# A change to a kernel

A Trainium2 kernel in raw Bass. Each change is traced through the code before it is run; then its result is given, and at the end why.

## The inputs

From the reference program:

~~~python
D_MODEL = 1024
BATCH = 1
SEQ = 256
DEPTH = 2
N_MIXERS = 2
MIX_WIDTH = 2 * D_MODEL
EPS = 1e-6
MEM_LEN = 256
MEM_HEADS = 4
MEM_WIDTH = MIX_WIDTH // 4
MEM_HEAD_DIM = MEM_WIDTH // MEM_HEADS
SSD_HEAD_DIM = 64
SSD_INNER = MIX_WIDTH - MEM_WIDTH
SSD_HEADS = SSD_INNER // SSD_HEAD_DIM
SSD_GROUPS = 4
SSD_HEADS_PER_GROUP = SSD_HEADS // SSD_GROUPS
SSD_STATE = 128
SSD_CONV = 4
SSD_CHUNK = 128
SSD_CONV_DIM = SSD_INNER + 2 * SSD_GROUPS * SSD_STATE
SSD_IN = SSD_INNER + SSD_CONV_DIM + SSD_HEADS + MEM_WIDTH
SB_HEAD_DIM = 128
SB_WIDTH = MIX_WIDTH - MEM_WIDTH
SB_HEADS = SB_WIDTH // SB_HEAD_DIM
SB_BLOCK = 128
SB_IN = 3 * SB_WIDTH + MEM_WIDTH
FFN_HIDDEN = ((-(-8 * D_MODEL // 3) + 255) // 256) * 256
N_SSD_LAYERS = (DEPTH + 1) // 2
N_SB_LAYERS = DEPTH // 2
kernel_name = "hybrid_ssd_stickbreak_memxattn_trunk"
~~~

The reference program's inputs, by name, type and shape:

~~~text
x: float32 [1, 256, 1024]
mem: float32 [1, 256, 1024]
mix_norm_g: float32 [2, 1024]
ffn_norm_g: float32 [2, 1024]
mem_norm_g: float32 [1024]
mem_w_kv: float32 [2, 1024, 1024]
mem_q_norm_g: float32 [2, 128]
mem_k_norm_g: float32 [2, 128]
ssd_w_in: float32 [1, 1024, 4632]
ssd_conv_w: float32 [1, 4, 2560]
ssd_conv_b: float32 [1, 2560]
ssd_dt_bias: float32 [1, 24]
ssd_a_log: float32 [1, 24]
ssd_d: float32 [1, 24]
ssd_norm_g: float32 [1, 1536]
ssd_w_out: float32 [1, 2048, 1024]
sb_w_in: float32 [1, 1024, 5120]
sb_q_norm_g: float32 [1, 128]
sb_k_norm_g: float32 [1, 128]
sb_w_out: float32 [1, 2048, 1024]
ffn_w_gate_up: float32 [2, 1024, 5632]
ffn_w_down: float32 [2, 2816, 1024]
~~~

## The kernel

This version passes the check below. Parts that the changes do not touch are left out, as marked.

~~~python
from contextlib import ExitStack
import concourse.bass as bass
from concourse import mybir
P = 128
SEQ, D, MEM = 256, 1024, 256
TOK = SEQ // P
KT = D // P
MIX = 2 * D
MEM_W = MIX // 4
MEM_HEADS = 4
INNER = MIX - MEM_W
GROUPS, STATE, HP = 4, 128, 64
HEADS = INNER // HP
HPG = HEADS // GROUPS
GW = INNER // GROUPS
CONV = 4
CONV_DIM = INNER + 2 * GROUPS * STATE
SB_HEADS = INNER // P
FFN = ((-(-8 * D // 3) + 255) // 256) * 256
EPS = 1e-6
FT = CONV_DIM // P
MT = MIX // P
HT = FFN // P
SCALE = float(P) ** -0.5
RING = 4
COLS = 512
UNIT_KT = 4
QM0 = INNER + CONV_DIM
DTQ = (HEADS + MEM_W) // 2
XB = INNER
# ... lines 31 to 37 left out
FFN_BLOCKS = FFN // 256
OUT0_ROWS = [12, 14, 0, 2, 4, 6, 8, 10]
OUT1_ROWS = [0, 2, 4, 6, 8, 10, 12, 14]
DOWN_ROWS = list(range(0, HT, 2))
# ... lines 42 to 49 left out
UNITS = U_DOWN1 + len(DOWN_ROWS)
U_SEG = 17
# ... lines 52 to 59 left out
PLAN = {u: [] for u in range(-1, UNITS)}
def _plan():
    def at(u, *steps):
        PLAN[u] += steps
    def block_end(name):
        names = [n for n, _, _ in IN0]
        if name in names:
            return U_IN0 + 2 * names.index(name) + 1
        return U_IN1 + 2 * [n for n, _, _ in IN1].index(name) + 1
    def input_transposes(u, p):
        at(u, *[("xT", p, t, h) for t in range(TOK) for h in range(2)])
# ... lines 71 to 95 left out
    at(17, ("xsn", 2, 0), ("xsn", 2, 1))
    at(17, ("hT", "km0", 0), ("hT", "km0", 1))
    gc = [(g, c) for g in range(GROUPS) for c in range(TOK)]
    for i in range(len(gc) + 2):
        if 1 <= i <= len(gc):
            at(U_SEG + i, ("seg", *gc[i - 1]))
        if i >= 2:
            g, c = gc[i - 2]
            at(U_SEG + i, ("yd", g, c))
            at(U_SEG + i, ("yo", g) if c else ("st", g))
    at(21, ("hT", "km1", 0), ("hT", "km1", 1))
    def memory_attention(l, u_scores, u_p0, u_o0, u_p1, u_o1):
        for u, (hp, t) in zip(u_scores, [(0, 0), (0, 1), (1, 0), (1, 1)]):
            at(u, ("sc", l, hp, t))
        at(u_p0, ("pT", l, 0), ("pT", l, 1))
        at(u_o0, ("mo", l, 0))
        at(u_p1, ("pT", l, 2), ("pT", l, 3))
        at(u_o1, ("mo", l, 1))
    at(26, ("gate", 0))
    memory_attention(0, (22, 23, 24, 25), 26, 27, 27, 27)
    at(27, ("gate", 1))
    at(28, *[("yT", j) for j in range(3)])
    at(29, *[("yT", j) for j in range(3, 6)])
    input_transposes(U_FFN0 - 1, 1)
    for l, u in ((0, U_FFN0), (1, U_FFN1)):
        for j in range(FFN_BLOCKS):
            at(u + 2 * j + 2, ("ffnT", l, j))
    input_transposes(U_IN1 - 1, 2)
    for n in ("qm1", "k0", "k1", "k2", "q0", "q1", "q2"):
        at(block_end(n) + 2, ("hT", n, 0), ("hT", n, 1))
    u = block_end("v0") + 1
    late = []
    for p in range(SB_HEADS // 2):
        a, b = 2 * p, 2 * p + 1
        at(u, ("z", a), ("z", b))
        at(u + 1, ("C", a), ("C", b))
        late += [(u + 2, ("O", a), ("O", b))]
        u += 2
    for step in late:
        at(*step)
    e = block_end("q2")
    memory_attention(1, (e, e, e + 2, e + 2), e + 4, e + 6, e + 7, e + 8)
    input_transposes(U_FFN1 - 1, 3)
_plan()
NO_BANK = ("gate", "silu", "seg")
USES = {s: i for i, s in enumerate(s for u in sorted(PLAN) for s in PLAN[u] if s[0] not in NO_BANK)}
NAT = {"qm0": ("hT", "qm0", 1), "B": ("xb", 0, 1), "C": ("xb", 1, 1), "xs0": ("xb", 2, 1),
       "xs1": ("xb", 3, 1), "xs2": ("xb", 4, 1), "km0": ("hT", "km0", 1), "km1": ("hT", "km1", 1)}
NAT.update({n: ("hT", n, 1) for n in ("qm1", "k0", "k1", "k2", "q0", "q1", "q2")})
NAT_ORDER = list(NAT)
HEAD_NORMS = [n for n in NAT_ORDER if n[0] in "kq"]
CONV_TILES = [12, 16, 0, 4, 8]
def trunk(nc, x, mem, mix_norm_g, ffn_norm_g, mem_norm_g, mem_w_kv, mem_q_norm_g, mem_k_norm_g,
          ssd_w_in, ssd_conv_w, ssd_conv_b, ssd_dt_bias, ssd_a_log, ssd_d, ssd_norm_g, ssd_w_out,
          sb_w_in, sb_q_norm_g, sb_k_norm_g, sb_w_out, ffn_w_gate_up, ffn_w_down, out):
    F, R, I32 = mybir.dt.float32, mybir.dt.float32r, mybir.dt.int32
    ACT, ALU, AX = mybir.ActivationFunctionType, mybir.AluOpType, mybir.AxisListType
    ctx = ExitStack()
    with ctx:
        def sb(name, shape, dt=F):
            return ctx.enter_context(nc.sbuf_tensor(name, shape, dt))
        def under(specs):
            guards = [nc.sbuf_tensor(*s) for s in specs]
            made = [g.__enter__() for g in guards]
            for g in reversed(guards):
                g.__exit__(None, None, None)
            return made
        UW = UNIT_KT * COLS
# ... lines 164 to 168 left out
        xr = sb("xr", [P, TOK, D])
# ... lines 170 to 176 left out
        ones = sb("ones", [P, P])
        ROWS_A, ROWS_B = 80 + 20 + 8, 16 + 12 + 6
        vrow = sb("vrow", [P, 3, P])
# ... lines 180 to 184 left out
        def cols(n):
            taken[0] += n
            return small[:, taken[0] - n:taken[0]]
        bias_b, alog_b, d_b = cols(HEADS), cols(HEADS), cols(HEADS)
# ... lines 189 to 203 left out
        bcT, xsT, bn, gm, xpad, xdte, seg = under(
            [("bcT", [P, 8, SEQ], F), ("xsT", [P, 4, SEQ], F), ("bn", [P, 4, P], F),
             ("gm", [P, GROUPS, 2, P], F), ("xpad", [P, 2, HPG, P], F), ("xdte", [P, GW], F),
             ("seg", [P, 2, HPG, P], F)])
        oT_hi0 = sb("oT_hi0", [P, MT, SEQ], R)
        oT_lo0 = sb("oT_lo0", [P, MT, SEQ], R)
# ... lines 210 to 218 left out
        memn = zs[:, :, 0:D]
# ... lines 220 to 224 left out
        def qmT(l, h):
            return qmT0[:, h:h + 2, :] if l == 0 else hg[h // 2][:].rearrange("p (a b) t -> p a (b t)", a=2)
        acc = [[ctx.enter_context(nc.psum_tensor(f"acc{i}{j}", [P, COLS], F)) for j in range(2)]
               for i in range(2)]
        bank = [ctx.enter_context(nc.psum_tensor(f"bank{i}", [P, COLS], F)) for i in range(4)]
        cs_rows = nc.dram_tensor("cs_rows", (TOK * GROUPS, HPG * P), F, kind="Internal").ap()
        sems = {}
        def S(name):
            if name not in sems:
                sems[name] = ctx.enter_context(nc.semaphore(name))
            return sems[name]
# ... lines 236 to 240 left out
        bank_read = [S(f"bank_read{i}") for i in range(4)]
        def col_unit(w, c0, width, half):
            rows = w[half * UNIT_KT * P:(half + 1) * UNIT_KT * P, c0:c0 + width]
            return rows.rearrange("(t p) n -> p t n", p=P)
        def gate_up_unit(l, j, half):
            return [col_unit(ffn_w_gate_up[l], g * FFN + j * 256, 256, half) for g in range(2)]
        def row_unit(w, kt):
            return w[kt * P:(kt + 2) * P, :].rearrange("(t p) n -> p t n", p=P)
        SRC = []
# ... lines 250 to 259 left out
        LANDED = []
        for u, (src, _) in enumerate(SRC):
            LANDED.append((LANDED[u - RING] if u >= RING else 0) + 16 * (2 if isinstance(src, list) else 1))
        ENDS = {}
        for i, (name, _, width) in enumerate(IN0):
            ENDS[U_IN0 + 2 * i + 1] = ("block", A_IN0 + i, name, width)
        for i, (name, _, width) in enumerate(IN1):
# ... lines 267 to 277 left out
        def wait_acc(eng, u, j, rows_j=None):
            kind, a = ENDS[u][:2]
            if j == (3 if kind == "rows" else 1):
                eng.wait_ge(unit_used, u + 1)
            else:
                eng.wait_ge(acc_done, done_before[a] + j + 1)
        ROWS_AT = [A_OUT0, A_DOWN0, A_OUT1, A_DOWN1]
        MODE = {}
# ... lines 286 to 294 left out
        def wait_acc_read(eng, a, j):
            eng.wait_ge(acc_free[a % 2], col_free[a] - TOK + j + 1)
        def T(step):
            return bank[USES[step] % 4]
        def wait_full(eng, step):
            eng.wait_ge(bank_full[USES[step] % 4], USES[step] // 4 + 1)
        def wait_read(eng, step):
            eng.wait_ge(bank_read[USES[step] % 4], USES[step] // 4 + 1)
        def filled(step, ins):
            ins.then_inc(bank_full[USES[step] % 4], 1)
        def read(step, ins):
            ins.then_inc(bank_read[USES[step] % 4], 1)
        BLOCK_ACC = {n: A_IN0 + i for i, (n, _, _) in enumerate(IN0)}
        BLOCK_ACC.update({n: A_IN1 + i for i, (n, _, _) in enumerate(IN1)})
        def natb(name):
            return nat[NAT_ORDER.index(name) % 2]
        def each(ap, n):
            return ap.unsqueeze(2).broadcast_to([P, ap.shape[1], n])
        def whole(ap, k):
            return ap.unsqueeze(1).broadcast_to([P, k, ap.shape[1]])
        def heads_of(c, g, n=HPG, first=0):
            at = c * HEADS + g * HPG + first
            return slice(at, at + n)
        def conv_w(j, ft):
            return vcol[:, j * FT + ft:j * FT + ft + 1]
        def conv_b(ft):
            return vcol[:, 80 + ft:81 + ft]
        MIX_G = ROWS_A + ROWS_B
        XT_GAIN = [MIX_G, ROWS_A, MIX_G + KT, ROWS_A + KT, 100]
        NORM_G = ROWS_A + 16
        MQ, MK, SQ_, SK_ = ROWS_A + 28, ROWS_A + 30, ROWS_A + 32, ROWS_A + 33
        def xt_index(step):
            if step[0] == "memT":
                return 4 + 2 * step[1] + step[2]
            _, p, t, h = step
            return (0 if p == 0 else 4 + 4 * p) + 2 * t + h
        SC_ORDER = [(l, hp, t) for l in range(2) for hp in range(2) for t in range(TOK)]
        block = ctx.enter_context(nc.Block())
        @block.sync
        def _(sp):
            def small_loads():
                rows = [(0, 0, ssd_conv_w[0].rearrange("j (f p) -> (j f) p", p=P)),
                        (0, 80, ssd_conv_b[0].rearrange("(f p) -> f p", p=P)),
                        (0, 100, mem_norm_g.rearrange("(f p) -> f p", p=P)),
                        (1, 0, ffn_norm_g.rearrange("l (f p) -> (l f) p", p=P)),
                        (1, 16, ssd_norm_g[0].rearrange("(f p) -> f p", p=P)),
                        (1, 28, mem_q_norm_g), (1, 30, mem_k_norm_g), (1, 32, sb_q_norm_g), (1, 33, sb_k_norm_g)]
                for b, r, v in rows:
                    sp.dma_start(vrow[r:r + v.shape[0], b, :], v).then_inc(S("vectors_landed"), 16)
                for dst, v in ((bias_b, ssd_dt_bias), (alog_b, ssd_a_log), (d_b, ssd_d)):
                    sp.dma_start(dst, v.broadcast_to([P, HEADS])).then_inc(S("head_vectors_landed"), 16)
                for t in range(TOK):
                    sp.dma_start(memn[:, t, :], mem[0, t * P:(t + 1) * P, :]).then_inc(S("mem_landed"), 16)
            def cs_out():
                wait_read(sp, ("csT",))
                sp.dma_start(cs_rows.rearrange("k (h t) -> (k h) t", h=HPG),
                             vrow[0:TOK * HEADS, 2, :]).then_inc(S("cs_rows_written"), 16)
            def decays_in(i):
                g, c = i // TOK, i % TOK
                sp.wait_ge(S("cs_rows_written"), 16)
                if i >= 2:
                    wait_full(sp, ("yd", g - 1, c))
                k = c * GROUPS + g
                sp.dma_start(seg[:, i % 2].rearrange("p h t -> p (h t)"),
                             cs_rows[k:k + 1, :].broadcast_to([P, HPG * P])).then_inc(S(f"decays_landed{i % 2}"), 16)
            for u in range(UNITS):
                if u == 2:
                    sp.wait_ge(S("x_landed0"), 16)
                if u == RING:
                    small_loads()
                src, n = SRC[u]
                if u >= RING:
                    sp.wait_ge(unit_used, u - RING + 1)
                srcs = src if isinstance(src, list) else [src]
                dst = raw[u % RING][:, 0:n].rearrange("p (t g n) -> p t g n", t=srcs[0].shape[1], g=len(srcs))
                for g, part in enumerate(srcs):
                    sp.dma_start(dst[:, :, g, :], part).then_inc(raw_landed[u % RING], 16)
                if u == 4 + RING:
                    cs_out()
                if U_SEG <= u - RING < U_SEG + TOK * GROUPS:
                    decays_in(u - RING - U_SEG)
        @block.gpsimd
        def _(pool):
            made = [0]
            def link(ins):
                made[0] += 1
                ins.then_inc(S("pool_seq"), 1)
                pool.wait_ge(S("pool_seq"), made[0])
            link(nc.gpsimd.memset(ones[:], 1.0))
            for m, op, cm, step in ((ident, ALU.is_equal, 1, -1), (tle, ALU.is_ge, -1, 1),
                                    (tlt, ALU.is_gt, -1, 1), (tgt, ALU.is_gt, 1, -1)):
                nc.gpsimd.affine_select(out=m[:], in_=ones[:], compare_op=op, fill=0.0, base=0,
                                        pattern=[[step, P]], channel_multiplier=cm).then_inc(S("masks"), 1)
            nc.gpsimd.memset(xpad[:].rearrange("p c h n -> p (c h n)"), 0.0).then_inc(S("xpad_clear"), 1)
            pool.wait_ge(S("xpad_clear"), 1)
            def scan_inputs(g, c):
                if g == 0 and c == 0:
                    for j in range(3):
                        for t in range(TOK):
                            wait_read(pool, ("xsn", j, t))
                    pool.wait_ge(S("dtdte"), 1)
                if g:
                    wait_full(pool, ("yd", g - 1, c))
                xg = y[:, c, g * GW:(g + 1) * GW].rearrange("p (j e n) -> p j e n", e=2, n=HP)
                xp = xpad[:, c].rearrange("p (j e) n -> p j e n", e=2)
                dg = dt[:, heads_of(c, g)].rearrange("p (j e) -> p j e", e=2)
                for e in range(2):
                    last = nc.gpsimd.tensor_tensor(xp[:, :, e, e * HP:(e + 1) * HP], xg[:, :, e, :],
                                                   each(dg[:, :, e], HP), ALU.mult)
                last.then_inc(S("xpad"), 1)
                if c == 0:
                    if g:
                        wait_full(pool, ("st", g - 1))
                    nc.gpsimd.tensor_tensor(xdte[:].rearrange("p (h n) -> p h n", n=HP),
                                            y[:, 0, g * GW:(g + 1) * GW].rearrange("p (h n) -> p h n", n=HP),
                                            each(dte[:, heads_of(0, g)], HP), ALU.mult).then_inc(S("xdte"), 1)
                pool.wait_ge(S("xpad"), 2 * g + c + 1)
                pool.wait_ge(S("xdte"), g + 1)
                yg = y[:, c, g * GW:(g + 1) * GW].rearrange("p (h n) -> p h n", n=HP)
                nc.gpsimd.tensor_tensor(yg, yg, each(d_b[:, heads_of(0, g)], HP), ALU.mult).then_inc(S("skip"), 1)
            def diag_mask(buf, s):
                v = buf[:, s].rearrange("p (b t) -> p b t", t=P)[:, 0:3:2, :]
                return nc.gpsimd.tensor_tensor(v, v, whole(tlt[:], 2), ALU.mult)
            for u in range(-1, UNITS):
                for step in PLAN[u]:
                    kind = step[0]
                    if kind == "seg":
                        scan_inputs(step[1], step[2])
                    elif kind == "yo":
                        g = step[1]
                        wait_read(pool, ("yd", g, 1))
                        wait_read(pool, step)
                        yg = y[:, 1, g * GW:(g + 1) * GW]
                        nc.gpsimd.tensor_tensor(yg, yg, yoff[:], ALU.add).then_inc(S("y_whole"), 1)
                    elif kind == "z":
                        wait_read(pool, step)
                        diag_mask(spb, step[1] % 2).then_inc(S("sp_masked"), 1)
                    elif kind == "C":
                        pool.wait_ge(S("w_exp"), step[1] + 1)
                        diag_mask(lsb, step[1] % 4).then_inc(S("w_masked"), 1)
        @block.scalar
        def _(act):
            made = [0]
            def link(ins):
                made[0] += 1
                ins.then_inc(S("act_seq"), 1)
                act.wait_ge(S("act_seq"), made[0])
            def f(out_, in_, func=ACT.Copy, **k):
                return nc.scalar.activation(out_, in_, func, **k)
            act.dma_start(vrow[0:16, 2, :], mix_norm_g.rearrange("l (f p) -> (l f) p", p=P)).then_inc(S("gain_landed"), 16)
            for t in range(TOK):
                act.dma_start(xr[:, t, :], x[0, t * P:(t + 1) * P, :]).then_inc(S(f"x_landed{t}"), 16)
            act.preload_act_table_set("natural_log_exp_and_others")
            split_at = [0]
            def split_to(u):
                while split_at[0] < min(u, UNITS):
                    v = split_at[0]
                    n = SRC[v][1]
                    act.wait_ge(raw_landed[v % RING], LANDED[v])
                    f(hi[v % RING][:, 0:n], raw[v % RING][:, 0:n]).then_inc(hi_ready, 1)
                    split_at[0] += 1
            ssq_sums = [0]
            def sum_squares(p, src):
                i = ssq_sums[0]
                for t in range(TOK):
                    f(sq[:], src[:, t, :], ACT.Square, accum_out=ssq_x[:, t:t + 1]).then_inc(S("x_ssq"), 1)
                    act.wait_ge(S("x_ssq"), TOK * i + t + 1)
                ssq_sums[0] += 1
# ... lines 463 to 499 left out
            def dt_scan():
                act.wait_ge(S("dt_biased"), 1)
                link(f(dta, dtv, ACT.Abs))
                link(f(dta, dta, ACT.Exp, scale=-1.0))
                f(dta, dta, ACT.Ln, bias=1.0).then_inc(S("dt_log"), 1)
                act.wait_ge(S("head_vectors_landed"), 48)
                f(alog_b, alog_b, ACT.Exp).then_inc(S("dt_log"), 1)
            def step_xT(step):
                i = xt_index(step)
                mem_ = step[0] == "memT"
                t, h = step[-2:]
                dst = (mT_hi if mem_ else aT_hi)[:, 4 * h:4 * h + 4, t * P:(t + 1) * P]
                act.wait_ge(S("hg"), i + 1)
                f(dst, hg[i % 2][:]).then_inc(S("aT_hi"), 1)
            def conv_first(i, h):
                step, n = ("xb", i, h), 2 * i + h
                ft = CONV_TILES[i] + 2 * h
                wait_full(act, step)
                if n >= 2:
                    act.wait_ge(S("conv_silu"), n - 1)
                for q in range(2):
                    last = f(conv[n % 2][:, q, :], T(step)[:, q * SEQ:(q + 1) * SEQ], ACT.Identity,
                             scale=conv_w(3, ft + q), bias=conv_b(ft + q))
                last.then_inc(S("conv_first"), 1)
            def conv_silu(i, h):
                wait_read(act, ("xb", i, h))
                if i >= 3 and h == 0:
                    wait_full(act, ("xsn", i - 3, 1))
                dst = bcT[:, 4 * i + 2 * h:4 * i + 2 * h + 2, :] if i < 2 else xsT[:, 2 * h:2 * h + 2, :]
                f(dst, conv[h][:], ACT.Silu).then_inc(S("conv_silu"), 1)
            def steps(step):
                kind = step[0]
                if kind in ("xT", "memT"):
                    step_xT(step)
                elif kind == "cs":
                    wait_read(act, step)
                    f(dte, dte, ACT.Exp).then_inc(S("cs_exp"), 1)
                    f(ecs, cs[:, HEADS:2 * HEADS], ACT.Exp).then_inc(S("cs_exp"), 1)
                elif kind == "hT":
                    _, name, h = step
# ... lines 540 to 567 left out
                elif kind == "st":
                    g = step[1]
                    wait_full(act, step)
                    if g:
                        wait_full(act, ("yo", g - 1))
                    read(step, f(state[:], T(step)[:, 0:GW]))
                elif kind == "gate":
                    half = step[1]
                    s = slice(0, 2 * COLS) if half == 0 else slice(2 * COLS, INNER)
                    for t in range(TOK):
                        f(zs[:, t, s], zs[:, t, s], ACT.Silu).then_inc(S("z_silu"), 1)
                    for g in (2 * half, 2 * half + 1):
                        act.wait_ge(S("gated"), g + 1)
                        for t in range(TOK):
                            at = 4 * half + 2 * t + g % 2
                            f(sq[:, 0:GW], y[:, t, g * GW:(g + 1) * GW], ACT.Square,
                              accum_out=ssqy[:, at:at + 1]).then_inc(S("y_ssq"), 1)
                            act.wait_ge(S("y_ssq"), TOK * g + t + 1)
                elif kind == "yT":
# ... lines 587 to 603 left out
                elif kind == "pT":
                    _, l, h = step
                    wait_full(act, step)
                    if h >= 2:
                        wait_full(act, ("mo", l, 0))
                    read(step, f(pmT[l][:, h % 2].rearrange("p m t -> p (m t)"), T(step)[:]))
                elif kind == "mo":
# ... lines 611 to 636 left out
                    f(b, b, ACT.Exp).then_inc(S("w_exp"), 1)
                elif kind == "O":
                    wait_full(act, step)
                    f(oT_hi1[:, step[1], :], T(step)[:, 0:SEQ]).then_inc(S("O_hi"), 1)
            for u in range(-1, UNITS):
                if ("xT", 0, 0, 0) in PLAN[u] or u in ENDS and ENDS[u][0] == "rows":
                    if u == UNITS - 1:
                        break
                    for t in range(TOK):
                        split_to(u + 2 + t)
                        for step in PLAN[u]:
                            if step[0] == "xT" and step[2] == t:
                                steps(step)
                    split_to(u + 4)
                    if u == -1:
                        for t in range(TOK):
                            act.wait_ge(S(f"x_landed{t}"), 16)
                        sum_squares(0, xr)
                    else:
                        i = ENDS[u][2]
                        act.wait_ge(S("x_added"), 4 * (i + 1))
                        sum_squares(i + 1, xr)
                    if u in (U_FFN0 - 1, U_FFN1 - 1):
                        act.preload_act_table_set("silu_and_others")
                    continue
                split_to(u + 3)
                if u in ENDS:
                    kind, a = ENDS[u][:2]
                    if kind == "block":
                        end_block(u, a, *ENDS[u][2:])
                        if ENDS[u][2] == "dtq0":
                            dt_scan()
                    elif kind == "ffn":
                        l, j = ENDS[u][2:]
                        if j == 0:
                            act.wait_ge(S("rstd"), 3 + 2 * l)
                        for t in range(TOK):
                            wait_acc(act, u, t)
                            f(sg[:, j % 2, t, :], acc[a % 2][t][:, 0:256], ACT.Silu,
                              scale=rstd_x[2 * l + 1][:, t:t + 1]).then_inc(S("gate_silu"), 1)
                for step in PLAN[u]:
                    steps(step)
                if u == 3:
                    act.wait_ge(S("mem_landed"), 32)
                    sum_squares(4, memn)
            for t in range(TOK):
                for h in range(2):
                    act.wait_ge(S("x_added"), 13 + 2 * t + h)
                    c = slice(h * COLS, (h + 1) * COLS)
                    act.dma_start(out[0, t * P:(t + 1) * P, c], xr[:, t, c]).then_inc(S("out_written"), 16)
            act.wait_ge(S("out_written"), 64)
        @block.vector
        def _(dve):
            made = [0]
            def link(ins):
                made[0] += 1
                ins.then_inc(S("dve_seq"), 1)
                dve.wait_ge(S("dve_seq"), made[0])
            v = nc.vector
            split_at = [0]
            def split_to(u):
                while split_at[0] < min(u, UNITS):
                    w = split_at[0]
                    n = SRC[w][1]
                    dve.wait_ge(hi_ready, w + 1)
                    v.tensor_tensor(lo[w % RING][:, 0:n], raw[w % RING][:, 0:n],
                                    hi[w % RING][:, 0:n].bitcast(F), ALU.subtract).then_inc(lo_ready, 1)
                    split_at[0] += 1
            def rsqrt(dst, ssq, n, count, done, nth):
                a, h, t = v8[:, 0:n], h8[:, 0:n], t8[:, 0:n]
                link(v.tensor_scalar(a, ssq, 1.0 / count, EPS, ALU.mult, ALU.add))
# ... lines 708 to 718 left out
            def row_norm(p, i):
                dve.wait_ge(S("x_ssq"), TOK * i)
                rsqrt(rstd_x[p], ssq_x, 2, D, S("rstd"), i)
            def input_tile(first):
                halves = [first[:-1] + (h,) for h in range(2)]
                mem_, t = first[0] == "memT", first[-2]
                for h, step in enumerate(halves):
                    g0 = XT_GAIN[4 if mem_ else step[1]] + 4 * h
                    wait_full(dve, step)
                    v.tensor_tensor(hg[h][:], T(step)[:].rearrange("p (k t) -> p k t", k=4),
                                    each(vcol[:, g0:g0 + 4], P), ALU.mult).then_inc(S("hg"), 1)
                for h, step in enumerate(halves):
                    sl = (slice(None), slice(4 * h, 4 * h + 4), slice(t * P, (t + 1) * P))
                    dve.wait_ge(S("aT_hi"), xt_index(step) + 1)
                    read(step, v.tensor_tensor((mT_lo if mem_ else aT_lo)[sl], hg[h][:],
                                               (mT_hi if mem_ else aT_hi)[sl].bitcast(F), ALU.subtract))
            def steps(step):
                kind = step[0]
                if kind == "par" and step[1] == 0:
# ... lines 738 to 748 left out
                elif kind == "cs":
# ... lines 750 to 752 left out
                    dve.wait_ge(S("cs_exp"), 2)
                    v.tensor_tensor(dte, dte, dt[:, 0:HEADS], ALU.mult).then_inc(S("dtdte"), 1)
                elif kind == "xb":
                    _, i, h = step
# ... lines 757 to 804 left out
                elif kind == "gate":
                    half = step[1]
                    dve.wait_ge(S("z_silu"), TOK * (half + 1))
                    dve.wait_ge(S("y_whole"), 2 * half + 2)
                    for g in (2 * half, 2 * half + 1):
                        s = slice(g * GW, (g + 1) * GW)
                        v.tensor_tensor(y[:, :, s], y[:, :, s], zs[:, :, s], ALU.mult).then_inc(S("gated"), 1)
                    dve.wait_ge(S("y_ssq"), TOK * 2 * (half + 1))
                    ryh = ry[:, 4 * half:4 * half + 4]
                    rsqrt(ryh, ssqy[:, 4 * half:4 * half + 4], 4, GW, S("y_rstd"), half + 1)
# ... lines 815 to 838 left out
                elif kind == "mo":
                    _, l, hp = step
                    dve.wait_ge(S("mo_hi"), 2 * l + hp + 1)
                    s = slice(12 + 2 * hp, 14 + 2 * hp)
                    read(step, v.tensor_tensor(oT_lo[l][:, s, :].rearrange("p h t -> p (h t)"), T(step)[:],
# ... lines 844 to 871 left out
            def head_norm(name):
                i = HEAD_NORMS.index(name)
                dve.wait_ge(S("squares"), i + 1)
                link(v.reduce_sum(ssq8, sq[:].rearrange("p (h n) -> p h n", n=P), axis=AX.X))
                rsqrt(r8, ssq8, 8, P, S("head_rstd"), i + 1)
                b = natb(name)[:].rearrange("p t (h n) -> p (t h) n", n=P)
                v.tensor_tensor(b, b, each(r8, P), ALU.mult).then_inc(S("nat_normed"), 1)
            for u in range(-1, UNITS):
                rows = u in ENDS and ENDS[u][0] == "rows"
                if u == -1 or rows:
                    if u == -1:
                        steps(("par", 0))
                    i = ENDS[u][2] + 1 if rows else 0
                    split_to(u + 2)
                    for t in range(TOK):
                        for h in range(2 if rows else 0):
                            wait_acc(dve, u, 2 * t + h)
                            xs_ = xr[:, t, h * COLS:(h + 1) * COLS]
                            v.tensor_tensor(xs_, acc[(ENDS[u][1] + t) % 2][h][:], xs_,
                                            ALU.add).then_inc(S("x_added"), 1)
                        split_to(u + 2 + t)
                        if u < UNITS - 1:
                            input_tile(("xT", i, t, 0))
                    if u < UNITS - 1:
                        split_to(u + 4)
                        row_norm(i, i + 2 if i else 1)
                    continue
                split_to(u + 3)
                if u in ENDS:
                    kind, a = ENDS[u][:2]
                    name = ENDS[u][2]
                    if kind == "block" and name == "dtq0":
                        dve.wait_ge(S("head_vectors_landed"), 48)
                        for t in range(TOK):
                            wait_acc_read(dve, a, t)
                        b2 = dtv.rearrange("p (t h) -> p t h", t=TOK)
                        v.tensor_tensor(b2, b2, whole(bias_b, TOK), ALU.add).then_inc(S("dt_biased"), 1)
                        dve.wait_ge(S("dt_log"), 2)
                        link(v.scalar_tensor_tensor(dt, dtv, 0.0, dta, ALU.max, ALU.add))
                        v.scalar_tensor_tensor(da.rearrange("p (t h) -> p t h", t=TOK),
                                               dt.rearrange("p (t h) -> p t h", t=TOK), -1.0,
                                               whole(alog_b, TOK), ALU.mult, ALU.mult).then_inc(S("da"), 1)
                    elif kind == "block" and (name in HEAD_NORMS or name == "dtq1"):
                        head_norm("qm0" if name == "dtq1" else name)
                    elif kind == "ffn":
                        l, j = ENDS[u][2:]
                        n = FFN_BLOCKS * l + j
                        if j >= 2:
                            wait_full(dve, ("ffnT", l, j - 2))
                        for t in range(TOK):
                            dve.wait_ge(S("gate_silu"), TOK * n + t + 1)
                            v.scalar_tensor_tensor(un[:, j % 2, t, :], acc[a % 2][t][:, 256:512],
                                                   rstd_x[2 * l + 1][:, t:t + 1], sg[:, j % 2, t, :],
                                                   ALU.mult, ALU.mult).then_inc(acc_free[a % 2], 1)
                for step in PLAN[u]:
                    steps(step)
                if u == 3:
                    row_norm(4, 2)
        @block.tensor
        def _(pe):
            mm = nc.tensor.matmul
            def begin(step):
                i = USES[step]
                if i >= 4:
                    pe.wait_ge(bank_read[i % 4], i // 4)
                return bank[i % 4]
            def tr(dst, src):
                return nc.tensor.transpose(dst, src, ident[:])
            def products(ps, stat_hi, stat_lo, mov_hi, mov_lo, first, last):
                mm(ps, stat_hi, mov_lo, start=first, stop=False)
                mm(ps, stat_hi, mov_hi, start=False, stop=False)
                return mm(ps, stat_lo, mov_hi, start=False, stop=last)
            def wait_acc_free(a, j):
                b = a - 2
                if b < 0:
                    return
                if b in MODE:
                    _, i, t = MODE[b]
                    pe.wait_ge(S("x_added"), 4 * i + 2 * t + j + 1)
                else:
                    wait_acc_read(pe, b, j)
            def col_products(u, a, half, t, width, act_hi, act_lo):
                s = u % RING
                pe.wait_ge(lo_ready, u + 1)
                if half == 0:
                    wait_acc_free(a, t)
                for k in range(UNIT_KT):
                    kt = half * UNIT_KT + k
                    tt, w = slice(t * P, (t + 1) * P), slice(k * width, (k + 1) * width)
                    last = products(acc[a % 2][t][:, 0:width], act_hi[:, kt, tt], act_lo[:, kt, tt],
                                    hi[s][:, w], lo[s][:, w], kt == 0, kt == KT - 1)
                return last
# ... lines 964 to 976 left out
            def steps(step):
# ... lines 978 to 981 left out
                if kind == "par" and step[1] == 0:
                    pe.wait_ge(S("gain_landed"), 16)
                    pe.wait_ge(S("masks"), 4)
                    last = nc.tensor.transpose(b[:, 0:16], vrow[0:16, 2, :], ident[0:16, 0:16])
                elif kind == "par":
                    pe.wait_ge(S("vectors_landed"), 144)
                    pe.wait_ge(S("masks"), 4)
                    nc.tensor.transpose(b[:, 0:ROWS_A], vrow[0:ROWS_A, 0, :], ident[0:ROWS_A, 0:ROWS_A])
                    last = nc.tensor.transpose(b[:, P:P + ROWS_B], vrow[0:ROWS_B, 1, :], ident[0:ROWS_B, 0:ROWS_B])
                elif kind == "xT":
                    _, p, t, h = step
                    if p == 0:
                        pe.wait_ge(S(f"x_landed{t}"), 16)
                    else:
                        pe.wait_ge(S("x_added"), 4 * (p - 1) + 2 * t + h + 1)
                    for k in range(4):
                        last = tr(b[:, k * P:(k + 1) * P], xr[:, t, (4 * h + k) * P:(4 * h + k + 1) * P])
                elif kind == "memT":
                    _, t, h = step
                    pe.wait_ge(S("mem_landed"), 32)
                    for k in range(4):
                        last = tr(b[:, k * P:(k + 1) * P], memn[:, t, (4 * h + k) * P:(4 * h + k + 1) * P])
                elif kind == "cs":
                    pe.wait_ge(S("da"), 1)
# ... lines 1006 to 1017 left out
                elif kind == "xb":
                    _, i, h = step
                    name = ["B", "C", "xs0", "xs1", "xs2"][i]
                    wait_acc_read_all(BLOCK_ACC[name])
                    for q in range(2):
                        for t in range(TOK):
# ... lines 1024 to 1067 left out
                elif kind == "sc":
                    _, l, hp, t = step
                    for h in range(2):
                        wait_read(pe, ("hT", f"km{l}", h))
                        wait_read(pe, ("hT", f"qm{l}", h))
                    for h in range(2):
                        hh = 2 * hp + h
# ... lines 1075 to 1083 left out
                elif kind == "mo":
                    _, l, hp = step
                    wait_acc_read_all(BLOCK_ACC[f"vm{l}"])
                    for h in range(2):
                        wait_read(pe, ("pT", l, 2 * hp + h))
                    for h in range(2):
                        c0 = (2 * hp + h) * P
# ... lines 1091 to 1099 left out
                elif kind == "z":
                    h = step[1]
                    for n in ("k", "q"):
                        wait_read(pe, ("hT", f"{n}{h // 4}", h % 4 // 2))
                    mm(b[:, 0:SEQ], kT[:, h, 0:P], qT[:, h, :], start=True, stop=True)
                    last = mm(b[:, SEQ:SEQ + P], kT[:, h, P:SEQ], qT[:, h, P:SEQ], start=True, stop=True)
# ... lines 1106 to 1112 left out
                elif kind == "O":
# ... lines 1114 to 1116 left out
                    if h % 4 == 0:
                        wait_acc_read_all(BLOCK_ACC[f"v{h // 4}"])
                    mm(b[:, 0:SEQ], vn[:, 0, h * P:(h + 1) * P], w[:, 0:SEQ], start=True, stop=False)
                    last = mm(b[:, P:SEQ], vn[:, 1, h * P:(h + 1) * P], w[:, SEQ:SEQ + P], start=False, stop=True)
                filled(step, last)
            def wait_acc_read_all(a):
                for t in range(TOK):
                    wait_acc_read(pe, a, t)
            def inputs_ready(p, t):
                for h in range(2):
                    wait_read(pe, ("memT", t, h) if p == 4 else ("xT", p, t, h))
            def column_phase(u0, a0, p, widths, memory=()):
                for i, width in enumerate(widths):
                    u, a = u0 + 2 * i, a0 + i
                    operand = (mT_hi, mT_lo) if i in memory else (aT_hi, aT_lo)
                    if i == 0:
                        inputs_ready(p, 0)
                        col_products(u, a, 0, 0, width, *operand)
                        for h in range(2):
                            steps(("xT", p, 1, h))
                        col_products(u + 1, a, 1, 0, width, *operand).then_inc(acc_done, 1)
                        inputs_ready(p, 1)
                        col_products(u, a, 0, 1, width, *operand).then_inc(unit_used, 1)
                        for step in PLAN[u]:
                            steps(step)
                        col_products(u + 1, a, 1, 1, width, *operand).then_inc(unit_used, 1)
                        for step in PLAN[u + 1]:
                            steps(step)
                        continue
                    if memory and i == min(memory):
                        for t in range(TOK):
                            inputs_ready(4, t)
                    for half in range(2):
                        last = col_products(u + half, a, half, 0, width, *operand)
                        if half == 1:
                            last.then_inc(acc_done, 1)
                        col_products(u + half, a, half, 1, width, *operand).then_inc(unit_used, 1)
                        for step in PLAN[u + half]:
                            steps(step)
            def row_phase(u0, a0, p, rows, needs, act_hi, act_lo):
                def part(i, t):
                    return row_products(u0 + i, a0, rows[i], t, i == 0, i == len(rows) - 1, act_hi, act_lo)
                n = len(rows)
                for i in range(n - 2):
                    for step in needs(rows[i]):
                        wait_read(pe, step)
                    part(i, 0)
                    part(i, 1).then_inc(unit_used, 1)
                    for step in PLAN[u0 + i]:
                        steps(step)
                for i in (n - 2, n - 1):
                    for step in needs(rows[i]):
                        wait_read(pe, step)
                    part(i, 0)
                part(n - 2, 1).then_inc(unit_used, 1)
                for h in range(2 if p else 0):
                    steps(("xT", p, 0, h))
                part(n - 1, 1).then_inc(unit_used, 1)
            for step in PLAN[-1]:
                if step[:1] + step[2:3] != ("xT", 1):
                    steps(step)
            column_phase(U_IN0, A_IN0, 0, [b[2] for b in IN0], [i for i, b in enumerate(IN0) if b[0][1:2] == "m"])
            row_phase(U_OUT0, A_OUT0, 1, OUT0_ROWS,
                      lambda kt: [("mo", 0, (kt - 12) // 2)] if kt >= 12 else [("yT", kt // 2)], oT_hi0, oT_lo0)
            column_phase(U_FFN0, A_FFN0, 1, [COLS] * FFN_BLOCKS)
            row_phase(U_DOWN0, A_DOWN0, 2, DOWN_ROWS, lambda kt: [("ffnT", 0, kt // 2)], uT_hi, uT_lo)
            column_phase(U_IN1, A_IN1, 2, [b[2] for b in IN1])
            row_phase(U_OUT1, A_OUT1, 3, OUT1_ROWS,
                      lambda kt: [("mo", 1, (kt - 12) // 2)] if kt >= 12 else [("O", kt), ("O", kt + 1)],
                      oT_hi1, oT_lo1)
            column_phase(U_FFN1, A_FFN1, 3, [COLS] * FFN_BLOCKS)
            row_phase(U_DOWN1, A_DOWN1, None, DOWN_ROWS, lambda kt: [("ffnT", 1, kt // 2)], uT_hi, uT_lo)
_INS = ["x", "mem", "mix_norm_g", "ffn_norm_g", "mem_norm_g", "mem_w_kv", "mem_q_norm_g", "mem_k_norm_g",
        "ssd_w_in", "ssd_conv_w", "ssd_conv_b", "ssd_dt_bias", "ssd_a_log", "ssd_d", "ssd_norm_g", "ssd_w_out",
        "sb_w_in", "sb_q_norm_g", "sb_k_norm_g", "sb_w_out", "ffn_w_gate_up", "ffn_w_down"]
def kernel(**inputs):
# ... lines 1193 to 1197 left out
    for name in _INS:
        a = np.ascontiguousarray(inputs[name])
        arrays[f"in_{name}"] = a
        args.append(nc.dram_tensor(f"in_{name}", a.shape, mybir.dt.from_np(a.dtype), kind="ExternalInput").ap())
    out = nc.dram_tensor("out", (1, SEQ, D), mybir.dt.float32, kind="ExternalOutput").ap()
# ... lines 1203 to 1205 left out
~~~

## The check

Each version is built for the chip and then run in the instruction-level simulator with its race detector on. The run must end, and the outputs must be finite and agree with the reference within bounds. A version can fail by a data race, a semaphore race, a deadlock, NaN or inf, wrong values, a read of memory that it has not written, or a refusal by the build. The simulator fills memory that was never written with NaN and refuses most reads of bytes that still belong to an earlier tile. The race detector takes semaphore waits and drains, with what follows from them, as order. Queue order serves between TensorE's matmuls and transposes, except in the row-tile case below; on another engine it does not order a compute instruction's write after an earlier compute instruction's read, whatever the distance. It also counts as data races, when nothing orders them, two engines on one PSUM bank and 32-partition quadrant, reads included; two matmuls from different row tiles of one tiling mode into one bank and quadrant; and two Pool instructions in which different Q7 cores both read or both write the same 16 partitions, the cores being counted from each operand's start partition. A wait on an engine's compute instruction covers its earlier compute instructions. Most reads of SBUF or PSUM bytes last written under another tensor's name are refused, padding included.

## Change 1, to the kernel above

~~~diff
--- before.py
+++ after.py
@@ -103,19 +103,19 @@
             g, c = gc[i - 2]
             at(U_SEG + i, ("yd", g, c))
             at(U_SEG + i, ("yo", g) if c else ("st", g))
-    at(21, ("hT", "km1", 0), ("hT", "km1", 1))
-    def memory_attention(l, u_scores, u_p0, u_o0, u_p1, u_o1):
+    def memory_attention(l, u_scores, u_p, u_o):
         for u, (hp, t) in zip(u_scores, [(0, 0), (0, 1), (1, 0), (1, 1)]):
             at(u, ("sc", l, hp, t))
-        at(u_p0, ("pT", l, 0), ("pT", l, 1))
-        at(u_o0, ("mo", l, 0))
-        at(u_p1, ("pT", l, 2), ("pT", l, 3))
-        at(u_o1, ("mo", l, 1))
+        for hp in range(2):
+            at(u_p[2 * hp], ("pT", l, 2 * hp))
+            at(u_p[2 * hp + 1], ("pT", l, 2 * hp + 1))
+            at(u_o[hp], ("mo", l, hp))
+    memory_attention(0, (21, 22, 23, 24), (23, 24, 26, 26), (26, 27))
     at(26, ("gate", 0))
-    memory_attention(0, (22, 23, 24, 25), 26, 27, 27, 27)
     at(27, ("gate", 1))
     at(28, *[("yT", j) for j in range(3)])
     at(29, *[("yT", j) for j in range(3, 6)])
+    at(30, ("hT", "km1", 0), ("hT", "km1", 1))
     input_transposes(U_FFN0 - 1, 1)
     for l, u in ((0, U_FFN0), (1, U_FFN1)):
         for j in range(FFN_BLOCKS):
@@ -134,10 +134,11 @@
     for step in late:
         at(*step)
     e = block_end("q2")
-    memory_attention(1, (e, e, e + 2, e + 2), e + 4, e + 6, e + 7, e + 8)
+    memory_attention(1, (e, e, e + 2, e + 2), (e + 4, e + 4, e + 7, e + 7), (e + 6, e + 8))
     input_transposes(U_FFN1 - 1, 3)
 _plan()
 NO_BANK = ("gate", "silu", "seg")
+EARLY = ("seg",)
 USES = {s: i for i, s in enumerate(s for u in sorted(PLAN) for s in PLAN[u] if s[0] not in NO_BANK)}
 NAT = {"qm0": ("hT", "qm0", 1), "B": ("xb", 0, 1), "C": ("xb", 1, 1), "xs0": ("xb", 2, 1),
        "xs1": ("xb", 3, 1), "xs2": ("xb", 4, 1), "km0": ("hT", "km0", 1), "km1": ("hT", "km1", 1)}
@@ -332,19 +333,10 @@
         block = ctx.enter_context(nc.Block())
         @block.sync
         def _(sp):
-            def small_loads():
-                rows = [(0, 0, ssd_conv_w[0].rearrange("j (f p) -> (j f) p", p=P)),
-                        (0, 80, ssd_conv_b[0].rearrange("(f p) -> f p", p=P)),
-                        (0, 100, mem_norm_g.rearrange("(f p) -> f p", p=P)),
-                        (1, 0, ffn_norm_g.rearrange("l (f p) -> (l f) p", p=P)),
-                        (1, 16, ssd_norm_g[0].rearrange("(f p) -> f p", p=P)),
-                        (1, 28, mem_q_norm_g), (1, 30, mem_k_norm_g), (1, 32, sb_q_norm_g), (1, 33, sb_k_norm_g)]
-                for b, r, v in rows:
-                    sp.dma_start(vrow[r:r + v.shape[0], b, :], v).then_inc(S("vectors_landed"), 16)
-                for dst, v in ((bias_b, ssd_dt_bias), (alog_b, ssd_a_log), (d_b, ssd_d)):
-                    sp.dma_start(dst, v.broadcast_to([P, HEADS])).then_inc(S("head_vectors_landed"), 16)
-                for t in range(TOK):
-                    sp.dma_start(memn[:, t, :], mem[0, t * P:(t + 1) * P, :]).then_inc(S("mem_landed"), 16)
+            def x_in(t):
+                for h in range(2):
+                    c = slice(h * COLS, (h + 1) * COLS)
+                    sp.dma_start(xr[:, t, c], x[0, t * P:(t + 1) * P, c]).then_inc(S(f"x_landed{t}{h}"), 16)
             def cs_out():
                 wait_read(sp, ("csT",))
                 sp.dma_start(cs_rows.rearrange("k (h t) -> (k h) t", h=HPG),
@@ -358,10 +350,11 @@
                 sp.dma_start(seg[:, i % 2].rearrange("p h t -> p (h t)"),
                              cs_rows[k:k + 1, :].broadcast_to([P, HPG * P])).then_inc(S(f"decays_landed{i % 2}"), 16)
             for u in range(UNITS):
-                if u == 2:
-                    sp.wait_ge(S("x_landed0"), 16)
+                if u in (0, 2):
+                    x_in(u // 2)
                 if u == RING:
-                    small_loads()
+                    for t in range(TOK):
+                        sp.dma_start(memn[:, t, :], mem[0, t * P:(t + 1) * P, :]).then_inc(S("mem_landed"), 16)
                 src, n = SRC[u]
                 if u >= RING:
                     sp.wait_ge(unit_used, u - RING + 1)
@@ -375,16 +368,22 @@
                     decays_in(u - RING - U_SEG)
         @block.gpsimd
         def _(pool):
-            made = [0]
-            def link(ins):
-                made[0] += 1
-                ins.then_inc(S("pool_seq"), 1)
-                pool.wait_ge(S("pool_seq"), made[0])
-            link(nc.gpsimd.memset(ones[:], 1.0))
+            nc.gpsimd.memset(ones[:], 1.0).then_inc(S("ones_made"), 1)
+            pool.wait_ge(S("ones_made"), 1)
             for m, op, cm, step in ((ident, ALU.is_equal, 1, -1), (tle, ALU.is_ge, -1, 1),
                                     (tlt, ALU.is_gt, -1, 1), (tgt, ALU.is_gt, 1, -1)):
                 nc.gpsimd.affine_select(out=m[:], in_=ones[:], compare_op=op, fill=0.0, base=0,
                                         pattern=[[step, P]], channel_multiplier=cm).then_inc(S("masks"), 1)
+            rows = [(0, 0, ssd_conv_w[0].rearrange("j (f p) -> (j f) p", p=P)),
+                    (0, 80, ssd_conv_b[0].rearrange("(f p) -> f p", p=P)),
+                    (0, 100, mem_norm_g.rearrange("(f p) -> f p", p=P)),
+                    (1, 0, ffn_norm_g.rearrange("l (f p) -> (l f) p", p=P)),
+                    (1, 16, ssd_norm_g[0].rearrange("(f p) -> f p", p=P)),
+                    (1, 28, mem_q_norm_g), (1, 30, mem_k_norm_g), (1, 32, sb_q_norm_g), (1, 33, sb_k_norm_g)]
+            for b, r, v in rows:
+                pool.dma_start(vrow[r:r + v.shape[0], b, :], v).then_inc(S("vectors_landed"), 16)
+            for dst, v in ((bias_b, ssd_dt_bias), (alog_b, ssd_a_log), (d_b, ssd_d)):
+                pool.dma_start(dst, v.broadcast_to([P, HEADS])).then_inc(S("head_vectors_landed"), 16)
             nc.gpsimd.memset(xpad[:].rearrange("p c h n -> p (c h n)"), 0.0).then_inc(S("xpad_clear"), 1)
             pool.wait_ge(S("xpad_clear"), 1)
             def scan_inputs(g, c):
@@ -442,8 +441,6 @@
             def f(out_, in_, func=ACT.Copy, **k):
                 return nc.scalar.activation(out_, in_, func, **k)
             act.dma_start(vrow[0:16, 2, :], mix_norm_g.rearrange("l (f p) -> (l f) p", p=P)).then_inc(S("gain_landed"), 16)
-            for t in range(TOK):
-                act.dma_start(xr[:, t, :], x[0, t * P:(t + 1) * P, :]).then_inc(S(f"x_landed{t}"), 16)
             act.preload_act_table_set("natural_log_exp_and_others")
             split_at = [0]
             def split_to(u):
@@ -574,6 +571,8 @@
                 elif kind == "gate":
                     half = step[1]
                     s = slice(0, 2 * COLS) if half == 0 else slice(2 * COLS, INNER)
+                    for name in (("z0", "z1"), ("z2",))[half]:
+                        wait_acc_read(act, BLOCK_ACC[name], 1)
                     for t in range(TOK):
                         f(zs[:, t, s], zs[:, t, s], ACT.Silu).then_inc(S("z_silu"), 1)
                     for g in (2 * half, 2 * half + 1):
@@ -643,14 +642,17 @@
                     if u == UNITS - 1:
                         break
                     for t in range(TOK):
-                        split_to(u + 2 + t)
+                        if u >= 0:
+                            split_to(u + 2 + t)
                         for step in PLAN[u]:
                             if step[0] == "xT" and step[2] == t:
                                 steps(step)
+                        split_to(u + 2 + t)
                     split_to(u + 4)
                     if u == -1:
                         for t in range(TOK):
-                            act.wait_ge(S(f"x_landed{t}"), 16)
+                            for h in range(2):
+                                act.wait_ge(S(f"x_landed{t}{h}"), 16)
                         sum_squares(0, xr)
                     else:
                         i = ENDS[u][2]
@@ -660,6 +662,9 @@
                         act.preload_act_table_set("silu_and_others")
                     continue
                 split_to(u + 3)
+                for step in PLAN[u]:
+                    if step[0] in EARLY:
+                        steps(step)
                 if u in ENDS:
                     kind, a = ENDS[u][:2]
                     if kind == "block":
@@ -675,7 +680,8 @@
                             f(sg[:, j % 2, t, :], acc[a % 2][t][:, 0:256], ACT.Silu,
                               scale=rstd_x[2 * l + 1][:, t:t + 1]).then_inc(S("gate_silu"), 1)
                 for step in PLAN[u]:
-                    steps(step)
+                    if step[0] not in EARLY:
+                        steps(step)
                 if u == 3:
                     act.wait_ge(S("mem_landed"), 32)
                     sum_squares(4, memn)
@@ -882,21 +888,27 @@
                     if u == -1:
                         steps(("par", 0))
                     i = ENDS[u][2] + 1 if rows else 0
-                    split_to(u + 2)
+                    if rows:
+                        split_to(u + 2)
                     for t in range(TOK):
                         for h in range(2 if rows else 0):
                             wait_acc(dve, u, 2 * t + h)
                             xs_ = xr[:, t, h * COLS:(h + 1) * COLS]
                             v.tensor_tensor(xs_, acc[(ENDS[u][1] + t) % 2][h][:], xs_,
                                             ALU.add).then_inc(S("x_added"), 1)
-                        split_to(u + 2 + t)
+                        if rows:
+                            split_to(u + 2 + t)
                         if u < UNITS - 1:
                             input_tile(("xT", i, t, 0))
+                        split_to(u + 2 + t)
                     if u < UNITS - 1:
                         split_to(u + 4)
                         row_norm(i, i + 2 if i else 1)
                     continue
                 split_to(u + 3)
+                for step in PLAN[u]:
+                    if step[0] in EARLY:
+                        steps(step)
                 if u in ENDS:
                     kind, a = ENDS[u][:2]
                     name = ENDS[u][2]
@@ -924,7 +936,8 @@
                                                    rstd_x[2 * l + 1][:, t:t + 1], sg[:, j % 2, t, :],
                                                    ALU.mult, ALU.mult).then_inc(acc_free[a % 2], 1)
                 for step in PLAN[u]:
-                    steps(step)
+                    if step[0] not in EARLY:
+                        steps(step)
                 if u == 3:
                     row_norm(4, 2)
         @block.tensor
@@ -991,7 +1004,7 @@
                 elif kind == "xT":
                     _, p, t, h = step
                     if p == 0:
-                        pe.wait_ge(S(f"x_landed{t}"), 16)
+                        pe.wait_ge(S(f"x_landed{t}{h}"), 16)
                     else:
                         pe.wait_ge(S("x_added"), 4 * (p - 1) + 2 * t + h + 1)
                     for k in range(4):
@@ -1172,9 +1185,15 @@
                 for h in range(2 if p else 0):
                     steps(("xT", p, 0, h))
                 part(n - 1, 1).then_inc(unit_used, 1)
+            def keep_warm(n):
+                for _ in range(n):
+                    mm(bank[3][:, 0:P], ones[:], ones[:], start=True, stop=True)
+            pe.wait_ge(S("ones_made"), 1)
+            keep_warm(7)
             for step in PLAN[-1]:
                 if step[:1] + step[2:3] != ("xT", 1):
                     steps(step)
+            keep_warm(10)
             column_phase(U_IN0, A_IN0, 0, [b[2] for b in IN0], [i for i, b in enumerate(IN0) if b[0][1:2] == "m"])
             row_phase(U_OUT0, A_OUT0, 1, OUT0_ROWS,
                       lambda kt: [("mo", 0, (kt - 12) // 2)] if kt >= 12 else [("yT", kt // 2)], oT_hi0, oT_lo0)
~~~

### Trace

1. Hunks in order.
   - `_plan`: `("hT","km1",·)` goes from unit 21 to 30. `memory_attention(0)` becomes scores at 21 to 24, pT at 23, 24, 26, 26, and mo at 26, 27. For layer 1 the second pT pair moves from e+7 (old `u_p1`) to e+7, so it is unchanged.
   - `EARLY = ("seg",)`.
   - sync: x arrives by halves on `x_landed{t}{h}`, and the small loads leave.
   - gpsimd: `pool_seq` becomes `ones_made`; twelve DMAs go into `vrow` and the head vectors.
   - scalar: the x DMAs are gone, `gate` gains `wait_acc_read`, the splits at u = -1 come later, and seg runs before the block end.
   - vector: the same split and seg moves.
   - tensor: x waits by half, and `keep_warm(7)` and `keep_warm(10)` write `bank[3][:, 0:P]`.

2. x loads. `x_in(0)` runs at u = 0 and `x_in(1)` at u = 2, each on its own semaphore with one DMA, so 16 means landed. PE's xT(0,t,h) reads xr columns (4h..4h+3)·128, which is exactly half h, after `x_landed{t}{h}` reaches 16. ACT waits for all four before `sum_squares(0, xr)`. The DVE add into xr comes after projections that depend on these. The removed sync wait on `x_landed0` only delayed queue traffic, and unit 2 writes raw[2]. Every visible reader is covered.

3. Small loads on Pool. Nine row DMAs give 144, the value PE's `par` waits for; three head vectors give 48, the value ACT and DVE wait for. Each semaphore has one stream, and every wait is for the full total, so partial completions mislead nobody. Rows 0:108 of block 0 are filled by 80+20+8, and rows 0:34 of block 1 by 16+12+4+2 (0, 16, 28, 30, 32, 33). No dtype is cast, and Pool may issue plain DMAs. The ACT gain load writes block 2, which is separate. Later Pool reads of `d_b` come after `dtdte`, which descends from DVE's wait on 48.

4. Pool `link`. The printed Pool body used it once, for `ones`. `ones_made` carries the same order to the affine_selects, and PE waits on it too. No orphan remains.

5. `keep_warm` on bank 3: does it hit a live use? DVE treats `par 0` first at u = -1, then xT(0,0,0). PE runs PLAN[-1] without t = 1. Part of `_plan` is left out, but with par first the uses are par 0 = 0, xT00 = 1, xT01 = 2, xT10 = 3, xT11 = 4. A later par would take bank 0 again as use 4, behind reads that DVE makes only after par, which the passing code could not survive. So banks 0, 1, 2 are in use during `keep_warm(10)`, and bank 3 is first filled by xT10 inside `column_phase`. No other engine reads bank 3 before `bank_full[3]` reaches 1. The warm matmuls and the xT10 transposes are all TensorE on the full 128 rows, so queue order serves. The operands are fp32 [128,128] in SBUF, and the output is 128 fp32 columns of one bank. `start=True` clears bits of bank 3 only, where no group is open. This closes.

6. Start-up deadlock? DVE: par, xT(0,0) both halves (hg 1, 2; waits for aT_hi), then `split_to(1)`, i.e. unit 0. ACT: aT_hi for t = 0, then unit 0. PE: `col_products(0,…)` needs lo_ready 1, which is supplied. Then come xT10 (no bank wait) and xT11, which needs bank_read[0] ≥ 1, given by par's read. DVE takes t = 1, and both engines then split unit 1, giving lo_ready 2 for PE's unit 1. `split_to(3)` follows with units 2 and 3 still ahead of PE's need. No cycle exists, since neither input tile waits for unit 1.

7. seg before the block end. Number the pairs k = 0..7: seg k is at unit 18+k and yd k at 19+k. The decay DMA k is issued when sync has u = 21+k, after `unit_used` ≥ 18+k, meaning unit 17+k is consumed. PE reaches that with splits and steps that ACT and DVE finished at or before 17+k: each split to u+3 already. The DMA also waits for yd k-2, which is in PLAN[17+k]; its bank reads are finished by ACT and DVE before unit 18+k. For k = 7: sync u = 28, unit 24 used, yd(2,1) at unit 24. No dependency on the deferred block end of 18+k appears. The seg bodies are left out, so their exact scratch accesses cannot be checked.

8. Earlier mo(0,0) against the `under` overlay. Byte offsets from the common base: bcT 0, xsT 8192, bn 12288, gm 14336, xpad 18432, xdte 24576, seg 26112, end 32256. oT_hi0 is 0 to 16384 and oT_lo0 16384 to 32768. mo(0,0) writes hi slices 12 and 13, bytes 12288 to 14336, which is bn. It writes lo slices 12 and 13, bytes 28672 to 30720, inside seg. Is either still read? PLAN[26] is yd(3,1), yo 3, mo(0,0), pT 2, pT 3, gate 0. The last st is at 25 and the last yd at 26, both before mo on PE. DVE writes lo only after `mo_hi`, which follows ACT's work on mo. ACT's mo body is left out, but it copies the bank PE fills, so PE's earlier seg and bn reads are covered. mo(0,1) stays at 27 over gm groups 0, 1 and the seg tail. The overlay holds.

9. pT reuse of pmT. ACT's pT 2 has `if h >= 2: wait_full(act, ("mo", l, 0))`. mo(0,0) now precedes pT 2 in the plan, and its PE part needs only reads of pT 0 and pT 1 from units 23, 24. PE, ACT and DVE share the order, so no crossing wait. pT 0 at 23 needs scores (0,0), (0,1) from 21, 22; pT 2 needs 23, 24.

10. Could the next scores at 23 overwrite probabilities that pT 0 and pT 1 still need? In the earlier plan all four scores (22 to 25) preceded the first pT at 26, so storage held four. Whether PE's pT wait is per pair, and whether pmT[0] aliases something live at 23, lies in omitted lines; no printed line shows a clash.

11. km1 at unit 30. sc(0,…) waits only for km0 (unit 17) and qm0. `natb("km1")` is index 7, nat[1]; the next nat[1] user is k0 (index 9) in IN1. Row phase OUT0 is 28 to 35 and PE runs plan steps for its first six units, so 30 is executed. Score step (1,…) comes later and waits for it. km1's head norm stays at its own block end.

12. gate waits. `wait_acc_read(act, …, 1)` asks for acc_free at `col_free[a]`, that block's own final count. z0 and z1 must be finished by 26 and z2 by 27, the last of 28 units; block ends precede non-EARLY steps. The increments are already in ordered use by PE's same waits. gate 1 needs y_whole 4, from yo 3 at 26.

13. Weighing. No printed place fails. The riskiest visible access is mo(0,0) writing over bn and seg, closed by PE executing st 3 and yd(3,1) before filling mo and by `dve.wait_ge(S("mo_hi"), …)`. The residual risk is aliasing or counts in the omitted bodies for the earlier pT and later km1. The forecast is a pass.

Verdict before the run: it passes the check (chance of passing: 76 in 100).

### Result

The version passed the check.

## Why change 1 passed

A near version failed with a data race:

~~~text
RaceCondition: Single-core race (core 0)
WRITE(oT_lo0) without proper synchronization with prior op READ(seg) which is PE instruction #874, but this WRITE is only synchronized with PE instructions through #845.
Prior Instruction I-4096 :  PE Matmult wait:S[xpad]>=8 out=[dt.float32@bank1_set:[[512, 128], [1, 128]]] in=[dt.float32@xpad_set+768:[[1536, 128], [1, 128]], dt.float32@seg_set+768:[[1536, 128], [1, 128]]] start_tensor_calc=True stop_tensor_calc=False tile_size=(128, 128) tile_position=(0, 0) 
[cut]
~~~

From that version to this one:

~~~diff
--- before.py
+++ after.py
@@ -111,5 +111,5 @@
             at(u_p[2 * hp + 1], ("pT", l, 2 * hp + 1))
             at(u_o[hp], ("mo", l, hp))
-    memory_attention(0, (21, 22, 23, 24), (23, 24, 25, 26), (25, 27))
+    memory_attention(0, (21, 22, 23, 24), (23, 24, 26, 26), (26, 27))
     at(26, ("gate", 0))
     at(27, ("gate", 1))
@@ -572,4 +572,6 @@
                     half = step[1]
                     s = slice(0, 2 * COLS) if half == 0 else slice(2 * COLS, INNER)
+                    for name in (("z0", "z1"), ("z2",))[half]:
+                        wait_acc_read(act, BLOCK_ACC[name], 1)
                     for t in range(TOK):
                         f(zs[:, t, s], zs[:, t, s], ACT.Silu).then_inc(S("z_silu"), 1)
@@ -641,8 +643,10 @@
                         break
                     for t in range(TOK):
-                        split_to(u + 2 + t)
+                        if u >= 0:
+                            split_to(u + 2 + t)
                         for step in PLAN[u]:
                             if step[0] == "xT" and step[2] == t:
                                 steps(step)
+                        split_to(u + 2 + t)
                     split_to(u + 4)
                     if u == -1:
@@ -885,5 +889,6 @@
                         steps(("par", 0))
                     i = ENDS[u][2] + 1 if rows else 0
-                    split_to(u + 2)
+                    if rows:
+                        split_to(u + 2)
                     for t in range(TOK):
                         for h in range(2 if rows else 0):
@@ -892,7 +897,9 @@
                             v.tensor_tensor(xs_, acc[(ENDS[u][1] + t) % 2][h][:], xs_,
                                             ALU.add).then_inc(S("x_added"), 1)
-                        split_to(u + 2 + t)
+                        if rows:
+                            split_to(u + 2 + t)
                         if u < UNITS - 1:
                             input_tile(("xT", i, t, 0))
+                        split_to(u + 2 + t)
                     if u < UNITS - 1:
                         split_to(u + 4)
@@ -1183,5 +1190,5 @@
                     mm(bank[3][:, 0:P], ones[:], ones[:], start=True, stop=True)
             pe.wait_ge(S("ones_made"), 1)
-            keep_warm(12)
+            keep_warm(7)
             for step in PLAN[-1]:
                 if step[:1] + step[2:3] != ("xT", 1):
~~~

The likeliest break is `mo(0,0)` writing over the overlay while the scan still reads it. From the printed shapes, `seg` fills bytes 26112 to 32256 from the common base, and its second buffer starts at 29184. `oT_lo0` slices 12 and 13 cover 28672 to 30720.

The near version put `mo(0,0)` at unit 25. The message names the pair: WRITE(oT_lo0) against PE #874, with order only through #845. That matmul waits for `xpad` 8 and reads `seg_set+768`, so it belongs to `yd(3,1)`, at `U_SEG + 9` = 26. The DVE write followed only the PE work up to `mo(0,0)`, which was issued before that read.

`memory_attention(0, (21, 22, 23, 24), (23, 24, 26, 26), (26, 27))` prevents this. The segment loop appends to `PLAN[26]` first, giving yd(3,1), yo 3, mo(0,0), pT 2, pT 3, gate 0. PE therefore fills the `mo` bank after the last `seg` read, and `dve.wait_ge(S("mo_hi"), ...)` carries that order to the write. The deciding rule, from the check's text, is that a wait on an engine's compute instruction covers its earlier compute instructions; later ones stay unordered. ACT's `mo` body is left out, so the link through `mo_hi` is only partly printed.

On a chip. No chip run of this version is shown, and a pass in the simulator leaves that open.

The trace in hindsight. The forecast was right. Step 8 decided it: its byte ranges and its order yd(3,1) before mo(0,0) in unit 26 recount correctly, and that order is what the near version lacked.

Step 6 is false in "`split_to(3)` follows with units 2 and 3": `split_at[0] < min(u, UNITS)` stops after unit 2, and unit 3 comes with `split_to(u + 3)` at u = 1. Step 7's "its bank reads are finished by ACT and DVE before unit 18+k" does not follow from the DMA's own wait: `decays_in` has only `wait_full`, which shows PE's fill. Step 9's "its PE part needs only reads of pT 0 and pT 1" is false: the printed `mo` step on PE first runs `wait_acc_read_all(BLOCK_ACC[f"vm{l}"])`, so it also needs the `vm0` block to be read.

Steps 5, 7, 8, 10, 11 and 12 leaned partly on left-out lines. The pass settles for the checker the doubts on score storage, pmT aliasing and the seg bodies.

To carry over. When a step that writes an overlaid buffer is moved earlier in a static schedule, list every last reader of the bytes under the old names, with its unit and its place within that unit. Where they are compute instructions, check that the write's wait descends from the last of them on each engine, or from a later compute instruction of that engine.
